# A change to a kernel

A Trainium2 kernel in Tile. Each change is traced through the code before it is run; then its result is given, and at the end why.

## The inputs

From the reference program:

~~~python
D_MODEL = 1024
BATCH = 1
SEQ = 512
DEPTH = 1
SSM_GROUP = 16
SSM_WIDTH = D_MODEL // 2
SSM_GROUPS = SSM_WIDTH // SSM_GROUP
SSM_STATE = 64
CONV_WIDTH = D_MODEL
CONV_K = 3
D_FF = 4 * D_MODEL
NORM_EPS = 1e-6
DT_MIN = 1e-3
DT_MAX = 1e-1
SPLIT_SIZES = (SSM_WIDTH, CONV_WIDTH, CONV_WIDTH, CONV_WIDTH, D_MODEL, D_MODEL)
IN_COLS = sum(SPLIT_SIZES)
SPLIT_POINTS = tuple(int(v) for v in np.cumsum(SPLIT_SIZES)[:-1])
CTX_LEN = 256
GRID_W = 64
MIX_W = D_MODEL
F_W = MIX_W // 2
F_GROUPS = 4
F_GROUP_W = F_W // F_GROUPS
DN_W = MIX_W - F_W
DN_HEADS = 4
DK = DN_W // DN_HEADS
DV = DN_W // DN_HEADS
QK_W = DN_HEADS * DK
V_W = DN_HEADS * DV
CONV_CH = 2 * QK_W + V_W
W_IN = F_W + CONV_CH + V_W + 4 * DN_HEADS
CHUNK = 64
N_GROUPS = 4
EXPERTS_PER_GROUP = 8
N_EXPERTS = N_GROUPS * EXPERTS_PER_GROUP
TOP_K = 2
D_EXPERT = D_MODEL // 2
MOE_BLOCK = 128
EPS = 1e-6
_drawn_inputs = setup_inputs
def setup_inputs(seed=0):
    out = dict(first_inputs(seed))
    for name, value in second_inputs(seed + 1).items():
        if name != "x":
            out[name + "_2"] = value
    return out
def setup_inputs(seed=0):
    import zlib
    import numpy as np
    out = dict(_drawn_inputs(seed))
    spreads = {}
    factors = {'lam_re': 64.0,
     'lam_im': 30.208,
     'log_dt': 28.752,
     'ssm_b_re': 39.779,
     'ssm_b_im': 31.544,
     'ssm_c_re': 38.712,
     'ssm_c_im': 40.552,
     'conv_b': 4.546,
     'norm_mlp_g': 2.725,
     'ctx_2': 5.347,
     'c_ctx_2': 8.0,
     'b_mod_2': 4.131,
     'norm1_g_2': 7.313,
     'onorm_g_2': 8.0,
     'norm2_g_2': 4.418,
     'b_group_2': 8.0,
     'b_router_2': 25.938,
     'final_g_2': 8.456}
    for name, (base, spread) in spreads.items():
        noise = np.random.default_rng([zlib.crc32(name.encode()), seed]).standard_normal(out[name].shape)
        drawn = base * np.exp(spread * noise) if base else spread * noise
        out[name] = __import__('jax').numpy.asarray(drawn.astype(out[name].dtype))
    for name, factor in factors.items():
        out[name] = (out[name] * factor).astype(out[name].dtype)
    return out
~~~

## The kernel

This version passes the check below. Parts that the changes do not touch are left out, as marked.

~~~python
import math
import numpy as np
from contextlib import ExitStack
from functools import partial
import concourse.bass as bass
from concourse import mybir
F32 = mybir.dt.float32
F32R = mybir.dt.float32r
BF16 = mybir.dt.bfloat16
I32 = mybir.dt.int32
AF = mybir.ActivationFunctionType
ALU = mybir.AluOpType
PSUM = bass.MemoryType.PSUM
P = 128
D = 1024
T = 512
# ... lines 17 to 22 left out
INLINE = 2
# ... lines 24 to 27 left out
def consts_np():
    f32 = np.float32
    p = np.arange(P)
    q = p % 64
    j64 = np.arange(64)
    j32 = np.arange(32)
    parts = {}
    parts["ident"] = np.eye(P)
    same = (p[:, None] // 64) == (p[None, :] // 64)
    parts["triF"] = same & (p[:, None] <= p[None, :])
    parts["triB"] = same & (p[:, None] >= p[None, :])
    parts["same"] = same
    parts["triS"] = p[:, None] < p[None, :]
    parts["mS0"] = j64[None, :] < q[:, None]
    parts["mS1"] = j64[None, :] > q[:, None]
    parts["mI0"] = j64[None, :] >= q[:, None]
    parts["mI1"] = j64[None, :] <= q[:, None]
    odd = (p // 32) % 2
    parts["qm"] = np.stack([odd - 1.0, -1.0 * odd, 1.0 - odd, odd], 1)
    parts["pm"] = np.stack([(p // 16) % 2 == 0, (p // 16) % 2 == 1], 1)
# ... lines 48 to 54 stand in the diff
        cols += v.shape[1]
    out["c_pack"] = np.concatenate([v.astype(f32) for v in parts.values()], 1)
    def cs(num, den):
        a = 2 * np.pi * ((num % den).astype(np.float64)) / den
        return np.cos(a).astype(f32), np.sin(a).astype(f32)
    c, s = cs(p[:, None] * p[None, :], P)
    out["c_dft1"] = np.concatenate([c, s], 1)
    t = np.arange(256)
    d2 = np.zeros((P, 2, 2, 2, 256), f32)
# ... lines 64 to 71 left out
class Kern:
    def __init__(self, tc, es, ins):
# ... lines 74 to 76 left out
        self.chunk = 0
# ... lines 78 to 81 left out
    def pool(self, name, bufs=1, space=None, es=None, **kw):
        es = es or self.es
        if space is None:
            return es.enter_context(self.tc.tile_pool(name=name, bufs=bufs, **kw))
        return es.enter_context(self.tc.tile_pool(name=name, bufs=bufs, space=space, **kw))
# ... lines 87 to 97 left out
    def weights(self, w, r0, kt, c0, cols):
# ... lines 99 to 102 left out
        for c in range(0, cols, P):
            H = self.wp.tile([P, 8, P], F32R, tag="wh", bufs=2, name=self.nm("wh"))
            L = self.wp.tile([P, 8, P], F32R, tag="wl", bufs=2, name=self.nm("wl"))
            nc.scalar.copy(H[:, :kt], W[:, :kt, c:c + P])
            self.lsub.tensor_sub(L[:, :kt], W[:, :kt, c:c + P], f(H[:, :kt]))
            yield H, L
    def accH(self, ps, H, aH, aL, k, sl=slice(None)):
        self.nc.tensor.matmul(ps, H[:, k], aH[:, k, sl], start=(k == 0), stop=False)
        self.nc.tensor.matmul(ps, H[:, k], aL[:, k, sl], start=False, stop=False)
    def acc3(self, ps, H, L, aH, aL, kt, sl=slice(None), begun=False):
# ... lines 113 to 117 left out
    def dense(self, w, aH, aL, consume, c0, ncols, r0=0, kt=8, fill=0, begun=()):
        m = 0
        for c in range(c0, c0 + ncols, 256):
            for H, L, *b in begun[m:] or self.weights(w, r0, kt, c, 256):
                ps = b[0] if b else self.pp.tile([P, T], F32, tag="acc", bufs=3, name=self.nm("acc"))
# ... lines 123 to 126 left out
    def split(self, src, H, L):
        self.nc.scalar.copy(H, src)
        self.nc.vector.tensor_sub(L, src, f(H))
    def rsqrt(self, out, v, w, q, scale, eps):
        V = self.nc.vector
        V.tensor_scalar(w, v, scale * 64 / 9, eps * 64 / 9, op0=ALU.mult, op1=ALU.add)
        V.tensor_scalar(out.bitcast(I32), w.bitcast(I32), -0.5, 1597463007.0, op0=ALU.mult, op1=ALU.add)
# ... lines 134 to 136 left out
        V.scalar_tensor_tensor(out, q, 5.0, out, op0=ALU.add, op1=ALU.mult)
        V.tensor_mul(q, out, out)
        V.scalar_tensor_tensor(q, q, -4.5 / 64, w, op0=ALU.mult, op1=ALU.mult)
        V.scalar_tensor_tensor(out, q, 1.5, out, op0=ALU.add, op1=ALU.mult)
# ... lines 141 to 144 left out
    def spread(self, ps, r, nt):
        nc = self.nc
        pt = self.pp.tile([P, T], F32, tag="tp", bufs=1, name=self.nm("tp"))
        nc.tensor.transpose(pt[:nt, :P], r, self.ident)
        rt = self.cp.tile([4, P], F32, tag="rt", bufs=2, name=self.nm("rt"))
        nc.vector.tensor_copy(rt[:nt], pt[:nt, :P])
        for t in range(nt):
            nc.tensor.matmul(ps[:, t * P:(t + 1) * P], self.ident[:nt, t:t + 1].broadcast_to([nt, P]), rt[:nt],
# ... lines 153 to 155 left out
    def exp_small(self, pool, out, x, shape, tag):
# ... lines 157 to 160 left out
        ki = pool.tile(shape, I32, tag=tag + "i", name=self.nm("ei"))
# ... lines 162 to 179 left out
    def setup(self):
# ... lines 181 to 189 left out
        ni = COFF["ident"][1]
        assert COFF["ident"][0] == 0
        nc.gpsimd.dma_start(pk[:, :ni], ins["c_pack"][:, :ni])
        self.c = {k: pk[:, o:o + n] for k, (o, n) in COFF.items()}
        self.ident = self.c["ident"]
# ... lines 195 to 197 left out
    def vectors(self):
# ... lines 199 to 218 left out
        ni = COFF["ident"][1]
# ... lines 220 to 226 left out
        pt = self.pp.tile([P, T], F32, tag="tp", bufs=1, name=self.nm("tp"))
        nc.tensor.transpose(pt[:, :32], lr, self.ident[:32, :32])
        nc.vector.tensor_copy(self.lam, pt[:, :32])
        tes.close()
    def transpose(self, out, in_, eng=None):
        nc = self.nc
        pt = self.pp.tile([P, T], F32, tag="tp", bufs=1, name=self.nm("tp"))
        nc.tensor.transpose(pt[:, :P], in_, self.ident)
        (eng or nc.vector).tensor_copy(out, pt[:, :P])
# ... lines 236 to 240 left out
    def to_cols(self, xt, take):
        for k in range(KD):
            pt = self.pp.tile([P, T], F32, tag="acc", bufs=3, name=self.nm("acc"))
            for t in range(4):
                self.nc.tensor.transpose(pt[:, t * P:(t + 1) * P], xt[:, t, k * P:(k + 1) * P], self.ident)
# ... lines 246 to 264 left out
    def s5_prep(self, kp, sp):
# ... lines 266 to 272 left out
        for g2 in range(2):
            src = ins["log_dt"][0].rearrange("(j g) -> g j", g=2)[g2:g2 + 1, :]
            nc.sync.dma_start(ldt[64 * g2:64 * g2 + 64, :], src.to_broadcast([64, 16]))
        V = nc.vector
# ... lines 277 to 281 left out
        V.tensor_scalar(k, k, MAGIC, None, op0=ALU.subtract)
# ... lines 283 to 289 left out
        V.tensor_scalar(q, r, 0.25, None, op0=ALU.mult)
# ... lines 291 to 295 left out
        V.scalar_tensor_tensor(s4, s4, 1.0, q, op0=ALU.add, op1=ALU.mult)
# ... lines 297 to 301 left out
        V.tensor_scalar(c4, c4, 1.0, None, op0=ALU.add)
# ... lines 303 to 331 left out
        abB = ab.unsqueeze(1).broadcast_to(FS)
        V.tensor_tensor(fa, abB, f(ph).unsqueeze(2).broadcast_to(FS), op=ALU.mult)
        V.tensor_scalar(fb, fa, MAGIC, MAGIC, op0=ALU.add, op1=ALU.subtract)
        V.tensor_sub(fa, fa, fb)
        V.tensor_tensor(fb, abB, pl.unsqueeze(2).broadcast_to(FS), op=ALU.mult)
# ... lines 337 to 348 left out
        qrB, qiB = (a.unsqueeze(2).broadcast_to(BS) for a in (qr, qi))
# ... lines 350 to 373 left out
    def s5(self, sp, u, zH, zL):
        nc = self.nc
        V, G = nc.vector, nc.gpsimd
        S = [P, T]
        def t(tag, bufs=1):
            return sp.tile(S, F32, tag=tag, bufs=bufs, name=self.nm(tag))
        st = {}
        for j in range(16):
            fr = t("fr")
            n = t("m1")
            V.tensor_tensor(fr.rearrange("p (a b) -> p a b", b=16),
                            self.fa[:, j, :32].unsqueeze(2).broadcast_to([P, 32, 16]),
# ... lines 386 to 435 left out
    def block1(self):
        nc, ins = self.nc, self.ins
        V, A = nc.vector, nc.scalar
        B = [P, KD, T]
# ... lines 440 to 465 left out
        cH = ap_.tile(B, F32R, tag="D", name="cH")
        cL = ap_.tile(B, F32R, tag="E", name="cL")
        cw, cb = self.v["conv_w"], self.v["conv_b"]
# ... lines 469 to 507 left out
        lp = tp = self.pool("late", es=aes)
# ... lines 509 to 511 left out
            s = tp.tile([P, T], F32, tag="sg", bufs=2, name=self.nm("sg"))
# ... lines 513 to 520 left out
        mH = ap_.tile(B, F32R, tag="D", name="mH")
        mL = ap_.tile(B, F32R, tag="E", name="mL")
        def take_gs(m, ps):
            s = tp.tile([P, T], F32, tag="sg", bufs=2, name=self.nm("sg"))
# ... lines 525 to 528 left out
        self.dense(w_in, xH, xL, take_gs, 3584, D, fill=1)
# ... lines 530 to 533 left out
        self.hT = hT = hp.tile(B, F32, tag="hT", name="hT")
# ... lines 535 to 548 left out
                s = tp.tile([P, T], F32, tag="sg", bufs=2, name=self.nm("sg"))
# ... lines 550 to 564 left out
            fH = ap_.tile(B, F32R, tag="D", name=self.nm("fH"))
            fL = ap_.tile(B, F32R, tag="E", name=self.nm("fL"))
            def take_f(m, ps):
                r = tp.tile([P, T], F32, tag="sg", bufs=2, name=self.nm("sg"))
# ... lines 569 to 573 left out
                ps = self.pp.tile([P, T], F32, tag="acc", bufs=3, name=self.nm("acc"))
                nc.tensor.matmul(ps, self.ones, sq, start=True, stop=True)
                w = tp.tile([P, T], F32, tag="sg", bufs=2, name=self.nm("sg"))
# ... lines 577 to 579 left out
                s = tp.tile([P, T], F32, tag="sg", bufs=2, name=self.nm("sg"))
# ... lines 581 to 587 left out
                            s = tp.tile([P, T], F32, tag="sg", bufs=2, name=self.nm("sg"))
# ... lines 589 to 670 left out
    def gates(self, dp, aH, aL, nt, ps=None):
        nc = self.nc
        V, A = nc.vector, nc.scalar
# ... lines 674 to 676 left out
            ps = self.pp.tile([P, T], F32, tag="acc", bufs=3, name=self.nm("acc"))
# ... lines 678 to 680 left out
        pt = self.pp.tile([P, T], F32, tag="tp", bufs=1, name=self.nm("tp"))
# ... lines 682 to 684 left out
        def t_(n):
            return dp.tile(S, F32, tag=n, name=self.nm(n))
# ... lines 687 to 692 left out
        A.activation(e, e, AF.Ln, bias=1.0)
        V.scalar_tensor_tensor(g, gx, 0.0, e, op0=ALU.max, op1=ALU.add)
        V.tensor_tensor(g, g, self.ea.unsqueeze(1).broadcast_to(S), op=ALU.mult)
        V.tensor_scalar(g, g, -1.0, None, op0=ALU.mult)
        return beta, g
    def delta(self, dp, nt, kT, k_tok, v_tok, beta, g, qT, Sb, fresh, E, oT):
        nc = self.nc
        V, A, M = nc.vector, nc.scalar, nc.tensor
# ... lines 701 to 705 left out
        def t_(tag, shape, dt=F32, bufs=1):
            return dp.tile(shape, dt, tag=tag, bufs=bufs, name=self.nm(tag))
# ... lines 708 to 711 left out
        ps = q_("gc")
# ... lines 713 to 721 left out
        V.tensor_tensor(egl, gl_ps, gc, op=ALU.subtract)
# ... lines 723 to 726 left out
        pt = self.pp.tile([P, T], F32, tag="tp", bufs=1, name=self.nm("tp"))
# ... lines 728 to 752 left out
        A.activation(Zf, Zf, AF.Exp, scale=-1.0)
# ... lines 754 to 819 left out
        D = {0: x1[:, :HT], 1: x2[:, HT:NI]}
# ... lines 821 to 828 left out
        for step in range(2):
            res = [q_("cp") for _ in range(nb2)]
            for i in range(NI):
                d, a = divmod(i, HT)
                for par in range(2):
                    src = slice(64 * par + 32 * (1 - d), 64 * par + 32 * (1 - d) + 32)
# ... lines 835 to 857 left out
        for d in range(2):
            u4 = U[:, d].rearrange("p (h t) j -> p h t j", t=nt)
            def sc(a):
# ... lines 861 to 963 left out
        ps = self.pp.tile([P, T], F32, tag="tp", bufs=1, name=self.nm("tp"))
# ... lines 965 to 967 left out
        pt = self.pp.tile([P, T], F32, tag="q", bufs=4, name=self.nm("pt"))
# ... lines 969 to 972 left out
        pt = self.pp.tile([P, T], F32, tag="tp", bufs=1, name=self.nm("tp"))
# ... lines 974 to 978 left out
        pt = self.pp.tile([P, T], F32, tag="tp", bufs=1, name=self.nm("tp"))
# ... lines 980 to 984 left out
        V, A = nc.vector, nc.scalar
# ... lines 986 to 1026 left out
            ps = self.pp.tile([P, T], F32, tag="acc", bufs=3, name=self.nm("acc"))
# ... lines 1028 to 1052 left out
    def x_path(self):
        nc, ins = self.nc, self.ins
        V, A, M, Q = nc.vector, nc.scalar, nc.tensor, nc.gpsimd
        B = [P, KD, T]
        nt = 4
        hT, hp = self.hT, self.hp
# ... lines 1059 to 1068 left out
            return self.pp.tile([P, T], F32, tag="acc", bufs=3, name=self.nm("acc"))
# ... lines 1070 to 1073 left out
        ps = acc_()
# ... lines 1075 to 1083 left out
        r1, e_ = (self.cp.tile([P, 4], F32, name=n) for n in ("r1", "s1"))
# ... lines 1085 to 1087 left out
        first = [(*hl, acc_()) for hl in self.weights(w, 0, 8, 1024, 256)]
# ... lines 1089 to 1108 left out
        def conv(tile_i, ps, out):
# ... lines 1110 to 1118 left out
            for n in range(nt_):
                A.activation(dg[:, n], self.ident, AF.Copy, scale=cols[n])
# ... lines 1121 to 1123 left out
        def behind(i, end):
            last = []
            def take(m, ps):
                y = y_()
                conv(i + m, ps, y)
                if last:
                    end(*last.pop())
                last.append((m, y))
                if m == 3:
                    end(*last.pop())
            return take
        def end_k(m, y):
            A.activation(y, y, AF.Silu)
            self.unit(y, kT[:, m], k_tok, nt, m)
        sq_ = dp.tile([P, 16], F32, name="ssq")
        def end_q(m, y):
            A.activation(qT[:, m], y, AF.Silu)
# ... lines 1141 to 1144 left out
        def end_v(m, y):
            A.activation(y, y, AF.Silu)
            self.tok(y, v_tok, nt, m)
        beta, g = self.gates(dp, xH, xL, nt, gps)
        self.rsqrt(r1, e_, *self.small4()[1:], 1.0 / D, 1e-6)
        pb = self.pp.tile([P, T], F32, tag="q", bufs=4, name=self.nm("bc"))
        self.spread(pb, r1, nt)
        for k in range(KD):
            V.scalar_tensor_tensor(hT[:, k], hT[:, k], gF[:, k:k + 1], pb, op0=ALU.mult, op1=ALU.mult)
        nc.scalar.dma_start(x2d, hT)
        E = hp.tile([P, 8, T], F32, tag="hT", name="E")
        late, Sb = {}, [self.S0]
        def oT_():
            late["o"] = dp.tile([P, 4, T], F32, tag="qT", name="oT")
            Sb.append(dp.tile([P, 8, P], F32, tag="pad0", name="S1"))
# ... lines 1160 to 1166 left out
        def take_z(m, ps):
            A.activation(zd[:, m], ps, AF.Silu)
        takes = {"k": (1024, behind(4, end_k)), "q": (512, behind(0, end_q)), "z": (2048, take_z),
                 "v": (1536, behind(8, end_v))}
        for part in ORDER.split():
            if len(part) == 3:
                c0, take = takes[part[0]]
                m0 = int(part[1])
                self.dense(w, xH, xL, lambda m, ps: take(m0 + m, ps), c0 + P * m0, P * int(part[2]),
                           begun=first if part[:2] == "k0" else ())
# ... lines 1177 to 1188 left out
        self.dense(w, xH, xL, lambda m, ps: A.copy(fT[:, m], ps), 0, 512)
# ... lines 1190 to 1196 left out
        for m in range(4):
# ... lines 1198 to 1202 left out
            for b in range(2):
# ... lines 1204 to 1211 left out
                A.copy(FH[:, 2 * b:2 * b + 2], pv)
# ... lines 1213 to 1238 left out
        on = self.v["onorm_g_2"]
        r, w_, q_ = self.small4(16)
        for t in range(nt):
            sq = y_()
            A.activation(sq, o_tok[:, t], AF.Square)
            V.tensor_reduce(w_[:, 4 * t:4 * t + 4], sq.rearrange("p (h e) -> p h e", h=4), axis=mybir.AxisListType.X,
# ... lines 1245 to 1248 left out
        for t in range(nt):
            o4 = o_tok[:, t].rearrange("p (h e) -> p h e", h=4)
            V.tensor_tensor(o4, o4, r[:, 4 * t:4 * t + 4].unsqueeze(2).broadcast_to([P, 4, P]), op=ALU.mult)
        for h in range(4):
            pt = self.pp.tile([P, T], F32, tag="q", bufs=4, name=self.nm("ot"))
            for t in range(nt):
                M.transpose(pt[:, t * P:(t + 1) * P], o_tok[:, t, h * P:(h + 1) * P], self.ident)
# ... lines 1256 to 1266 left out
        self.acc = rp.tile([P, 4, D], F32, name="x3")
# ... lines 1268 to 1272 left out
        gd = self.dr.tile([2, D], F32, name="gd")
# ... lines 1274 to 1279 left out
        ps = self.pp.tile([P, T], F32, tag="tp", bufs=1, name=self.nm("tp"))
        for k in range(KD):
            M.matmul(ps[:, :36], mx[:, 24 + k:25 + k].broadcast_to([P, P]), self.wr[:, k], start=(k == 0), stop=(k == KD - 1))
        V.tensor_add(self.br, self.br, ps[:, :36])
        V.tensor_tensor(self.wr, self.wr, G2.unsqueeze(2).broadcast_to([P, 8, 36]), op=ALU.mult)
        lt_ps = self.pp.tile([P, T], F32, tag="q", bufs=4, name="lt")
        def take_2(m, ps):
# ... lines 1287 to 1296 left out
            if m % 4 == 3:
                for t in range(4):
                    ps = self.pp.tile([P, T], F32, tag="q", bufs=4, name=self.nm("x3"))
                    for k in range(4):
                        M.transpose(ps[:, k * P:(k + 1) * P], hs[m - 3 + k][:, t * P:(t + 1) * P], self.ident)
                    A.copy(self.acc[:, t, P * (m - 3):P * (m + 1)], ps)
        self.dense(ins["w_out_2"][0], mO, mOl, take_2, 0, D, r0=512, kt=4)
        ps = acc_()
# ... lines 1305 to 1310 left out
    def route(self, lt_ps, r2):
        nc, ins = self.nc, self.ins
        V, A, M = nc.vector, nc.scalar, nc.tensor
        rp = self.rp
        self.xmd = self.dr.tile([T + 1, D], F32, name="xmd")
        es = ExitStack()
        self.ew.append(self.pool("ewb", reuse_waits="tile"))
        self.lp = lp = self.pool("lists")
        self.rank = lp.tile([P, 4, 32], F32, name="rank")
        self.vals = vals = lp.tile([P, 4, 16, 6], F32R, name="vals")
        self.toks = lp.tile([P, 4, 2], F32R, name="toks")
        self.extra = lp.tile([1, 33], I32, name="extra")
        self.both = lp.tile([1, 16], I32, name="both")
# ... lines 1324 to 1328 left out
        for h in range(2):
            A.copy(lt[:, 256 * h:256 * h + 256], lt_ps[64 * h:64 * h + 36, :256])
        lg_ps = self.pp.tile([P, T], F32, tag="tp", bufs=1, name="lg")
        for t in range(4):
            M.transpose(lg_ps[:, 36 * t:36 * t + 36], lt[:, t * P:(t + 1) * P], self.ident[:36, :36])
        for t in range(4):
            A.activation(self.rows[t].rearrange("q (h k p) -> q h k p", h=2, k=4),
                         self.acc[:, t].rearrange("q (h p k) -> q h k p", h=2, k=4), AF.Copy, scale=r2[:, t:t + 1])
# ... lines 1337 to 1341 left out
        def t_(*shape, dt=F32):
            cnt[0] += 1
            return xp.tile([P, *shape], dt, name=f"rt{cnt[0]}")
        L = t_(4, 36)
        V.tensor_tensor(L, lg_ps[:, :144].rearrange("p (t c) -> p t c", c=36),
                        r2.unsqueeze(2).broadcast_to([P, 4, 36]), op=ALU.mult)
        V.tensor_tensor(L, L, self.br.unsqueeze(1).broadcast_to([P, 4, 36]), op=ALU.add)
        X = mybir.AxisListType.X
        iota = self.c["iota"]
        def bc(a, n):
            return a.unsqueeze(2).broadcast_to([P, 4, n])
        def first_max(a, n):
            m, q, pm, oh = t_(4), t_(4, n), t_(4), t_(4, n)
            V.tensor_reduce(m, a, axis=X, op=ALU.max)
            V.tensor_tensor(q, a, bc(m, n), op=ALU.is_equal)
            V.scalar_tensor_tensor(q, q, -100.0, iota[:, :n].unsqueeze(1).broadcast_to([P, 4, n]),
                                   op0=ALU.mult, op1=ALU.add)
            V.tensor_reduce(pm, q, axis=X, op=ALU.min)
            V.tensor_tensor(oh, q, bc(pm, n), op=ALU.is_equal)
            return m, oh
        def softmax(a, m, n):
# ... lines 1363 to 1365 left out
            V.tensor_reduce(s, e, axis=X, op=ALU.add)
# ... lines 1367 to 1369 left out
        def pick(e, oh, n):
            q, s = t_(4, n), t_(4)
            V.tensor_mul(q, e, oh)
            V.tensor_reduce(s, q, axis=X, op=ALU.add)
# ... lines 1374 to 1378 left out
        ogB = og.unsqueeze(3).broadcast_to(S4)
        V.tensor_tensor(el, L[:, :, 4:].rearrange("p t (g e) -> p t g e", g=4), ogB, op=ALU.mult)
        V.tensor_reduce(elg, el.rearrange("p t g e -> p t e g"), axis=X, op=ALU.add)
# ... lines 1382 to 1386 left out
        def spread(a, b):
            V.tensor_tensor(a.rearrange("p t (g e) -> p t g e", g=4), ogB, b.unsqueeze(2).broadcast_to(S4), op=ALU.mult)
        V.tensor_add(oh12, o1, o2)
        spread(mk, oh12)
        V.tensor_copy(self.toks, self.c["tok"].unsqueeze(2).broadcast_to([P, 4, 2]))
        V.tensor_copy(vals[:, :, :, 0], self.c["tok"].unsqueeze(2).broadcast_to([P, 4, 16]))
# ... lines 1393 to 1403 left out
        V.tensor_scalar(ov, ov, MAGIC, MAGIC, op0=ALU.add, op1=ALU.subtract)
        V.tensor_scalar(ov, ov, 0.0, None, op0=ALU.max)
        V.tensor_copy(self.extra[:, :32], ov)
        V.tensor_reduce(q, ov, axis=X, op=ALU.max)
# ... lines 1408 to 1420 left out
        V.tensor_tensor(w12, o1, bc(p1, 8), op=ALU.mult)
        V.tensor_tensor(e2, o2, bc(p2, 8), op=ALU.mult)
# ... lines 1423 to 1425 left out
        v4 = vals.rearrange("p t (b a) v -> p t a b v", a=2)
# ... lines 1427 to 1429 left out
        V.tensor_scalar(tk, self.c["tok"], -float(T), None, op0=ALU.add)
        V.tensor_tensor(d2, s4[:, :, :, 0], s4[:, :, :, 1], op=ALU.add)
        for a in range(2):
            V.scalar_tensor_tensor(v4[:, :, a, :, 1], d2[:, :, a], float(T), bc(tk, 8), op0=ALU.mult, op1=ALU.add)
# ... lines 1434 to 1439 left out
    def moe(self, out):
        nc, ins, tc = self.nc, self.ins, self.tc
        V, A, M = nc.vector, nc.scalar, nc.tensor
        X = mybir.AxisListType.X
        mp = self.pool("moe", reuse_waits="tile")
        pp = self.pool("mps", space=PSUM)
        acc = self.acc
        wg, wu, wd = (ins[f"w_{n}_2"][0] for n in ("gate", "up", "down"))
        iota = self.c["iota"]
        r1 = self.rp.tile([P, 4, 512], F32, tag="h3a", name="moe1")
# ... lines 1450 to 1456 stand in the diff
            return pp.tile([P, 512], F32, tag=tag, bufs=bufs, name=self.nm(tag))
        def expert(i):
            return i % 4 * 8 + i // 4
        def chunk(name, dt=F32):
            c = self.chunk % NW
            self.chunk += 1
            return self.ew[c >= NA].tile([P, 2048], dt, tag=f"ew{c}", name=self.nm(name))
        def load(i):
            e = expert(i)
            ts = []
            for w, k0, n in ((wu, 0, 4), (wg, 0, 4), (wu, 4, 4), (wg, 4, 4), (wd, 0, 2), (wd, 2, 2)):
                tl = chunk("ew")
                if UNGATED < self.chunk <= NW:
                    A.copy(tl[0:1, 0:1], go)
                nc.sync.dma_start(tl.rearrange("p (k c) -> p k c", k=n),
                                  w[e, k0 * P:(k0 + n) * P].rearrange("(k p) c -> p k c" if n == 2 else "(p k) c -> p k c", p=P))
                ts.append(tl.rearrange("p (k c) -> p k c", k=n))
            return ts
        def onehot(p):
            oh = t_("oh", [P, 4, P], F32R, 2, self.lp)
            V.tensor_tensor(oh.rearrange("p t (e s) -> p t e s", e=2),
                            iota[:, :64].unsqueeze(1).unsqueeze(1).broadcast_to([P, 4, 2, 64]),
                            ranks(p).unsqueeze(3).broadcast_to([P, 4, 2, 64]),
                            op=ALU.is_equal)
            return oh
        def per_slot(oh, v):
            pw = p_("cb", 3)
            for t in range(4):
                M.matmul(pw[:, :v.shape[-1]], oh[:, t], v[:, t], start=(t == 0), stop=(t == 3))
            return pw
# ... lines 1487 to 1493 stand in the diff
            return idx
        def listed(pw, n, tag):
            w = t_("wv" + tag, [P, 2, 3], F32, 4)
            V.tensor_scalar(w[:, :, 0:3:2], pw[:, 0:2].unsqueeze(1).broadcast_to([P, 2, 2]), float(T), None, op0=ALU.add)
            V.tensor_reduce(w[:, :, 1], pw[:, 2:6].rearrange("p (e v) -> p e v", e=2), axis=X, op=ALU.add)
            for b in range(0, P, 2 * n):
                V.tensor_copy(w[b + n:b + 2 * n, 0], w[b:b + n, 0])
                V.tensor_copy(w[b:b + n, 1], w[b + n:b + 2 * n, 1])
# ... lines 1502 to 1518 stand in the diff
            return w, targets(w, 64, "")
        def columns():
            for hf in range(2):
                ps = p_("xt", 2)
                for k in range(4):
                    kk = 4 * hf + k
                    M.transpose(ps[:, k * P:(k + 1) * P], xt[:, kk * P:(kk + 1) * P], self.ident)
                for k in range(4):
# ... lines 1527 to 1533 stand in the diff
                if k >= start:
                    for fn in between[:3 if k < 6 else 1 if k == 6 else 0]:
                        fn()
                        between.remove(fn)
# ... lines 1538 to 1553 stand in the diff
            dn = p_("dn", 1)
            for q in range(4):
                for j in range(2):
                    M.matmul(dn[64 * j:64 * j + 64], hT[:, q], ws[4 + q // 2][:, q % 2, 512 * j:512 * j + 512],
                             start=(q == 0), stop=(q == 3), tile_position=(0, 64 * j), skip_group_check=True)
            self.turn = 4 - self.turn
            y = r1[:, self.turn]
            V.scalar_tensor_tensor(y, dn, wsl, m5, op0=ALU.mult, op1=ALU.mult)
            return y
        def down(ws, hT, wsl, idf, yy, tag=""):
            y = outputs(ws, hT, wsl)
            for j in range(2):
                cs = slice(512 * j, 512 * j + 512)
                a, b = slice(64 * j, 64 * j + 64), slice(64 - 64 * j, P - 64 * j)
                A.copy(yy[a, cs], y[a])
                V.tensor_sub(yy[b, cs], y[a], f(yy[a, cs]))
            oT = t_("oh" + tag, [P, T], F32R) if tag else t_("oh", [P, T], F32R, 2, self.lp)
            V.tensor_scalar(oT, iota, idf, None, op0=ALU.is_equal)
            return oT, yy
        def combined(es):
            def part(j, t):
                cs = slice(512 * j, 512 * j + 512)
                ps = p_("cb", 3)
                for n, (oT, yy) in enumerate(es):
                    M.matmul(ps, oT[:, t * P:(t + 1) * P], yy[:, cs], start=(n == 0), stop=(n == len(es) - 1))
                V.tensor_add(acc[:, t, cs], acc[:, t, cs], ps)
            return [partial(part, j, t) for j in range(2) for t in range(4) if es]
        def places(rank, o, n, tag):
            oh = t_("oh" + tag, [P, 4, P], F32R)
            ne = rank.shape[2]
            rk = t_("rk" + tag, [P, 4, ne])
            V.tensor_scalar(rk, rank, -float(o), None, op0=ALU.add)
            S_ = [P, 4, ne, n]
            for r in range(0, P, ne * n):
                V.tensor_tensor(oh[:, :, r:r + ne * n].rearrange("p t (e s) -> p t e s", e=ne),
                                iota[:, :n].unsqueeze(1).unsqueeze(1).broadcast_to(S_),
                                rk.unsqueeze(3).broadcast_to(S_), op=ALU.is_equal)
# ... lines 1591 to 1597 stand in the diff
                M.transpose(ps[:, 64 * k:64 * k + 64], xt1[r:r + 64, k * P:k * P + P], self.ident[r:r + 64, r:r + 64])
            return ps
        def normed(ps, xb):
            S_ = [P, 8, 64]
            V.tensor_tensor(xb, ps.rearrange("p (k s) -> p k s", k=8), self.gs[:, 0].unsqueeze(2).broadcast_to(S_), op=ALU.mult)
            V.tensor_tensor(xb, xb, self.gs[:, 1].unsqueeze(2).broadcast_to(S_), op=ALU.add)
            return xb
        def block_up(ws, xb, h):
            gu = p_("dn", 1)
            for k in range(8):
                for o in range(4):
                    j, c = divmod(o, 2)
                    M.matmul(gu[32 * o:32 * o + 32, :256], xb[:, k, 32 * h:32 * h + 32],
                             ws[2 * (k // 4) + j][:, k % 4, 256 * c:256 * c + 256],
                             start=(k == 0), stop=(k == 7), tile_position=(0, 32 * o), skip_group_check=True)
            sb, hb = (t_(n, [P, 256])[:64] for n in ("sb", "hb"))
            A.activation(sb, gu[64:, :256], AF.Silu)
            V.tensor_mul(hb, gu[:64, :256], sb)
            return hb
        def block_down(ws, w, hb, h, sx):
            pt = p_("tr", 1)
            for c in range(2):
                M.transpose(pt[:, c * 64:c * 64 + 64], hb[:, c * P:c * P + P], self.ident[:64, :64])
            hT = t_("hTb", [P, 4, 32])
            V.tensor_copy(hT.rearrange("p (c h) s -> p h c s", h=2), pt[:, :P].rearrange("p (h c s) -> p h c s", h=2, c=2))
            dn = p_("dn", 1)
            for q in range(4):
                for o in range(4):
                    M.matmul(dn[32 * o:32 * o + 32, :256], hT[:, q], ws[4 + q // 2][:, q % 2, 256 * o:256 * o + 256],
# ... lines 1627 to 1629 left out
            if sx is not None:
                scatter(sx, yb, 4)
                return
            yH = t_("hb", [P, 256], F32R)
            A.copy(yH, yb)
            for o in range(4):
                cs, a = slice(256 * o, 256 * o + 256), slice(32 * o, 32 * o + 32)
                A.copy(yyb[32 * h:32 * h + 32, cs], yb[a])
                V.tensor_sub(yyb[64 + 32 * h:96 + 32 * h, cs], yb[a], f(yH[a]))
        def more(p, pw):
            idx, w = index(pw, "1"), listed(pw, 32, "1")
            at = t_("at", [P, 1], bufs=3)
            V.tensor_scalar(at, pw[:, 0:1], float(T), None, op0=ALU.add)
            nx = nc.values_load(self.both[0:1, p:p + 1], min_val=0, max_val=28,
                                engines=[mybir.EngineType.Pool])
            with tc.If(nx > 0):
                gather(xt1[:64], idx[:64])
            return w, at, targets(w, 32, "1") if p < 15 else None
        def further(pw):
            w = listed(pw, 64, "2")
            idx = t_("idx2", [64, 2], I32, 2, self.lp)
            V.tensor_copy(idx, w[:64, :, 0])
            return idx, w
        def rows2(far, h):
            gather(xt1[64:], far[0][:, h:h + 1])
# ... lines 1655 to 1663 stand in the diff
            return nc.values_load(self.extra[0:1, e:e + 1], min_val=0, max_val=14, **kw)
        def longer(i, ws, nx, first, xb, far):
            w, sx = first[0], first[2]
            if sx is not None:
                sx = sx[:, i % 2:i % 2 + 1]
            with tc.If(nx > 0):
                with tc.If(nx > 1) as more_:
                    hb = block_up(ws, xb, i % 2)
                    wide_up(ws)
                    block_down(ws, w[:, i % 2], hb, i % 2, sx)
                    wide_down(ws, far[1][:, i % 2])
                    with ExitStack() as ies:
                        for b in range(1, INLINE):
                            ies.enter_context(tc.If(nx > 1 + 2 * b))
                            far = further(per_slot(places(ranks(i // 2), 96 + 64 * b, 64, "b"), vals(i // 2)))
                            rows2(far, i % 2)
                            wide_up(ws)
                            wide_down(ws, far[1][:, i % 2])
                with more_.Else():
                    block_down(ws, w[:, i % 2], block_up(ws, xb, i % 2), i % 2, sx)
# ... lines 1684 to 1686 left out
        with tc.high_priority():
            ohs = [onehot(p) for p in range(2)]
            pw = per_slot(ohs[0], self.toks)
            gather(xt, index(pw, ""))
            go = t_("go", [1, 1])
            A.copy(go, xt[0:1, 0:1])
        w0 = listed(per_slot(ohs[0], vals(0)), 64, "")
        wv = [(w0, targets(w0, 64, ""))]
        nc.scalar.dma_start(m5[:64], self.mod5[:, :512].to_broadcast([64, 512]))
        nc.scalar.dma_start(m5[64:], self.mod5[:, 512:].to_broadcast([64, 512]))
# ... lines 1697 to 1699 left out
        yyb, yx = t_("yyb", [P, D], F32R), t_("rows3", [P, D], F32R, pool=self.rp)
        for j in range(2):
            V.tensor_scalar(yyb[:, 512 * j:512 * j + 512], iota, 0.0, None, op0=ALU.mult)
            A.activation(xt1[:, 512 * j:512 * j + 512], iota, AF.Copy, scale=0.0)
        columns()
        oh1, oh2 = places(ranks(0), 64, 32, "b"), places(ranks(0), 96, 64, "2")
        firsts, far = [], None
        def ahead():
            nonlocal far
# ... lines 1709 to 1715 stand in the diff
            if h == 0 and p < 14:
                oh = onehot(p + 2)
# ... lines 1718 to 1750 stand in the diff
                else:
                    pw2 = per_slot(oh2, vals(p + 1))
            w, sx = wv[p]
            if p < 15:
# ... lines 1755 to 1761 stand in the diff
            elif i == 29:
# ... lines 1763 to 1796 stand in the diff
                cs = slice(512 * j, 512 * j + 512)
                parts[4 * j + t]()
                A.activation(sq[:, cs], acc[:, t, cs], AF.Square, accum_out=s2[:, t, j:j + 1])
            if t % 2:
                ss, r, w, q = (mp.tile([P, 2], F32, name=f"f{n}{t}") for n in "srwq")
                V.tensor_add(ss, s2[:, t - 1:t + 1, 0], s2[:, t - 1:t + 1, 1])
                self.rsqrt(r, ss, w, q, 1.0 / D, 1e-6)
                rr[t - 1], rr[t] = r[:, 0:1], r[:, 1:2]
        for t in range(4):
            a = acc[:, t]
# ... lines 1807 to 1809 left out
            else:
                V.scalar_tensor_tensor(a, a, rr[t], fg, op0=ALU.mult, op1=ALU.mult)
            (nc.sync, nc.scalar)[t % 2].dma_start(out[t * P:(t + 1) * P, :], a)
    def run(self, out):
        self.ppes = ExitStack()
# ... lines 1815 to 1821 stand in the diff
        self.ppes.close()
        self.moe(out)
_INS = ["x", "norm_mix_g", "w_in", "b_in", "lam_re", "lam_im", "log_dt", "ssm_b_re", "ssm_b_im", "ssm_c_re",
        "ssm_c_im", "ssm_d", "w_glu_a", "w_glu_b", "conv_w", "conv_b", "w_conv_out", "w_out", "norm_mlp_g", "w_ff1",
        "w_ff2", "norm_final_g", "c_2", "ctx_2", "c_ctx_2", "w_mod_2", "b_mod_2", "norm1_g_2", "w_in_2", "conv_w_2",
# ... lines 1827 to 1832 left out
def kernel(**inputs):
# ... lines 1834 to 1838 left out
    data = {n: np.ascontiguousarray(inputs[n]) for n in _INS}
    data.update(CONSTS)
    for name, a in data.items():
        arrays[f"in_{name}_dram"] = a
        ins[name] = nc.dram_tensor(f"in_{name}_dram", a.shape, mybir.dt.from_np(a.dtype), kind="ExternalInput").ap()
# ... lines 1844 to 1848 left out
~~~

## The check

Each version is built for the chip and then run in the instruction-level simulator with its race detector on. The run must end, and the outputs must be finite and agree with the reference within bounds. A version can fail by a data race, a semaphore race, a deadlock, NaN or inf, wrong values, a read of memory that it has not written, or a refusal by the build. The simulator fills memory that was never written with NaN and refuses most reads of bytes that still belong to an earlier tile. Tile gives a tile its slot at its first write; tiles of one tag take their slots in the order in which the code first writes them, while other ready work may be reordered; a deadlock over slots is found when the kernel is built.

## Change 1, to the kernel above

~~~diff
--- before.py
+++ after.py
@@ -48,7 +48,7 @@
     parts["ab"] = np.tile(np.concatenate([np.arange(32) * 16, np.arange(16)]), (P, 1))
     parts["iota"] = np.tile(np.arange(T), (P, 1))
     parts["tok"] = np.stack([p + P * t - T for t in range(4)], 1)
-    parts["sc"] = np.stack([4 * T + p // 64, 2 * (p % 64), 8 * T + p // 32, 4 * (p % 32)], 1)
+    parts["sc"] = np.stack([4 * T + p // 64, 8 * T + p // 32], 1)
     out, off, cols = {}, {}, 0
     for k, v in parts.items():
         off[k] = (cols, v.shape[1])
@@ -1450,7 +1450,7 @@
         yr = self.rp.tile([P, 2, D], F32R, tag="h3b", name="moey")
         xt, xs, xt1 = (self.rp.tile([P, D], F32, tag=f"rows{t}", name=f"moe2{t}") for t in range(3))
         xs = xs.rearrange("p (k s) -> p k s", k=8)
-        m5, sg, hid = r1[:, 0], r1[64:, 2], r1[:64, 2]
+        m5 = r1[:, 0]
         def t_(tag, shape, dt=F32, bufs=1, pool=mp):
             return pool.tile(shape, dt, tag=tag, bufs=bufs, name=self.nm(tag))
         def p_(tag, bufs):
@@ -1487,7 +1487,7 @@
         def gather(out_, idx):
             nc.gpsimd.indirect_dma_start(
                 out=out_, out_offset=None, in_=self.xmd,
-                in_offset=bass.IndirectOffsetOnAxis(ap=idx, axis=0))
+                in_offset=bass.IndirectOffsetOnAxis(ap=idx, axis=0), bounds_check=T - 1, oob_is_err=False)
         def index(pw, tag):
             idx = t_("idx" + tag, [P, 1], I32, 2, self.lp)
             V.tensor_scalar(idx, pw[:, 0:1], float(T), None, op0=ALU.add)
@@ -1502,17 +1502,16 @@
             return w
         def targets(w, n, tag):
             m = P // n
-            base, own = (self.c["sc"][:, m - 2 + i:m - 1 + i] for i in range(2))
-            q, a = (t_(x + tag, [P, 2]) for x in ("tq", "ta"))
+            a = t_("ta" + tag, [P, 2])
             sx = t_("sx" + tag, [P, 2], I32, 4)
-            V.scalar_tensor_tensor(q, w[:, :, 2], float(T), own.broadcast_to([P, 2]), op0=ALU.is_equal, op1=ALU.mult)
             V.tensor_scalar(a, w[:, :, 2], -float(T), float(m), op0=ALU.add, op1=ALU.mult)
-            V.scalar_tensor_tensor(sx, a, base, q, op0=ALU.add, op1=ALU.add)
+            V.tensor_scalar(sx, a, self.c["sc"][:, m // 2 - 1:m // 2], None, op0=ALU.add)
             return sx
         def scatter(sx, src, m):
             nc.gpsimd.indirect_dma_start(
                 out=self.yd.rearrange("r (m c) -> (r m) c", m=m),
-                out_offset=bass.IndirectOffsetOnAxis(ap=sx, axis=0), in_=src, in_offset=None)
+                out_offset=bass.IndirectOffsetOnAxis(ap=sx, axis=0), in_=src, in_offset=None,
+                bounds_check=2 * T * m - 1, oob_is_err=False)
         def fetch(pw):
             gather(xt, index(pw, ""))
             w = listed(pw, 64, "")
@@ -1527,7 +1526,7 @@
                     kk = 4 * hf + k
                     A.activation(xs[:, kk], ps[:, k * P:(k + 1) * P], AF.Identity, scale=self.gs[:, 0, kk:kk + 1],
                                  bias=self.gs[:, 1, kk:kk + 1])
-        def gate_up(ws, xs, s0, tag="gu", bufs=1, between=(), start=4):
+        def gate_up(ws, xs, s0, gh, tag="gu", bufs=1, between=(), start=4):
             gu = p_(tag, bufs)
             between = list(between)
             for k in range(8):
@@ -1538,16 +1537,16 @@
                 for j in range(2):
                     M.matmul(gu[64 * j:64 * j + 64], xs[:, k, s0:s0 + 64], ws[2 * (k // 4) + j][:, k % 4],
                              start=(k == 0), stop=(k == 7), tile_position=(0, 64 * j), skip_group_check=True)
-            A.activation(sg, gu[64:], AF.Silu)
-            V.tensor_mul(hid, gu[:64], sg)
+            A.activation(gh[64:], gu[64:], AF.Silu)
+            V.tensor_mul(gh[:64], gu[:64], gh[64:])
             for fn in between:
                 fn()
-        def hidden(first=V.tensor_copy):
+        def hidden(gh, put=V.tensor_copy):
             pt = p_("tr", 1)
             for q in range(4):
-                M.transpose(pt[:, q * 64:(q + 1) * 64], hid[:, q * P:(q + 1) * P], self.ident[:64, :64])
+                M.transpose(pt[:, q * 64:(q + 1) * 64], gh[:64, q * P:(q + 1) * P], self.ident[:64, :64])
             hT = t_("hT", [P, 4, 64])
-            for q, put in ((0, first), (2, V.tensor_copy)):
+            for q in (0, 2):
                 put(hT[:, q:q + 2], pt[:, 64 * q:64 * q + 128].rearrange("p (k s) -> p k s", k=2))
             return hT
         def outputs(ws, hT, wsl):
@@ -1591,7 +1590,8 @@
             return oh
         def ranks(p):
             return self.rank[:, :, expert(2 * p):expert(2 * p) + 9:8]
-        xb1 = r1[:, 3].rearrange("p (k s) -> p k s", k=8)
+        gh, gh2 = r1[:, 2], t_("gh2", [P, 512])
+        xb1 = t_("xb1", [P, 8, 64])
         def prepare(r):
             ps = p_("xt", 2)
             for k in range(8):
@@ -1655,9 +1655,9 @@
         def vals(p):
             return self.vals[:, :, p]
         def wide_up(ws):
-            gate_up(ws, normed(prepare(64), t_("xb2", [P, 8, 64])), 0, "cb", 3)
+            gate_up(ws, normed(prepare(64), t_("xb2", [P, 8, 64])), 0, gh2, "cb", 3)
         def wide_down(ws, w):
-            for fn in combined([down(ws, hidden(), w[:, 1:2], w[:, 0:1], yx, "b")]):
+            for fn in combined([down(ws, hidden(gh2), w[:, 1:2], w[:, 0:1], yx, "b")]):
                 fn()
         def length(i, **kw):
             e = expert(i)
@@ -1709,7 +1709,25 @@
             wv.append(fetch(per_slot(ohs[1], vals(1))))
             firsts.append(more(0, per_slot(oh1, vals(0))))
             far = further(per_slot(oh2, vals(0)))
-        pair = []
+        def read_back(tl, t):
+            for j in range(2):
+                V.tensor_add(acc[:, t], acc[:, t], tl[:, j])
+        def longest():
+            last = 1 + 2 * INLINE
+            with tc.If(most > last):
+                for i in range(32):
+                    nx = length(i)
+                    with tc.If(nx > last):
+                        ws = load(i)
+                        rc = t_("rc", [P, 4, 2])
+                        V.tensor_scalar(rc, ranks(i // 2), -32.0 * last, None, op0=ALU.add)
+                        with tc.For_i(last, nx, 2):
+                            V.tensor_scalar(rc, rc, -64.0, None, op0=ALU.add)
+                            far = further(per_slot(places(rc, 0, 64, "b"), vals(i // 2)))
+                            rows2(far, i % 2)
+                            wide_up(ws)
+                            wide_down(ws, far[1][:, i % 2])
+        pair, back = [], []
         nx = length(0, engines=engs)
         for i in range(32):
             p, h = divmod(i, 2)
@@ -1718,33 +1736,32 @@
             ws = load(i)
             if i == 31:
                 for t in range(4):
-                    tl = chunk("yd").rearrange("p (c d) -> p c d", c=2)
-                    nc.sync.dma_start(tl, self.yd[:2 * T].rearrange("(c t p) d -> t p c d", c=2, p=P)[t])
-                    for j in range(2):
-                        V.tensor_add(acc[:, t], acc[:, t], tl[:, j])
+                    back.append(chunk("yd").rearrange("p (c d) -> p c d", c=2))
+                    nc.sync.dma_start(back[t], self.yd.rearrange("(c t p) d -> t p c d", c=2, p=P)[t])
+                longest()
+                for t in range(2):
+                    read_back(back[t], t)
             if i:
                 with tc.If(length(i, engines=[mybir.EngineType.Pool]) > 1):
                     rows2(far, h)
             if h and p < 15:
                 oh2 = places(ranks(p + 1), 96, 64, "2")
-            if h == 0 and 0 < p < 15:
-                oh1 = places(ranks(p + 1), 64, 32, "b")
-            gate_up(ws, xs, 64 * h, between=combined(pair) if i == 31 else [] if i else [ahead],
-                    start=4 if i else 1)
+            gate_up(ws, xs, 64 * h, gh, between=[] if i else [ahead], start=4 if i else 1)
             if i == 0:
                 with tc.If(length(0, engines=[mybir.EngineType.Pool]) > 1):
                     rows2(far, 0)
-                oh1 = places(ranks(1), 64, 32, "b")
+                xb = normed(prepare(0), xb1)
             nx0, nx = nx, length(i + 1, engines=engs) if i < 31 else None
-            pw = pw1 = pw2 = None
-            if h == 0:
+            longer(i, ws, nx0, firsts[p], xb, far)
+            if h == 0 and p < 15:
+                oh1 = places(ranks(p + 1), 64, 32, "b")
+            pw = pw1 = pw2 = ps = None
+            if h and p < 15:
+                columns()
                 ps = prepare(0)
-            else:
-                if p < 15:
-                    columns()
                 if p < 14:
                     pw = per_slot(oh, vals(p + 2))
-            hT = hidden(V.tensor_copy if h else A.copy)
+            hT = hidden(gh, A.copy)
             if p < 15:
                 if h == 0:
                     pw1 = per_slot(oh1, vals(p + 1))
@@ -1755,7 +1772,7 @@
                 scatter(sx[:, h:h + 1], outputs(ws, hT, w[:, h, 1:2]), 2)
             else:
                 pair.append(down(ws, hT, w[:, h, 1:2], w[:, h, 0:1], yr[:, h]))
-            if h == 0:
+            if ps:
                 xb = normed(ps, xb1)
             if pw:
                 wv.append(fetch(pw))
@@ -1763,34 +1780,20 @@
                 nc.scalar.dma_start(xt, ins["final_g_2"].rearrange("(a d) -> a d", a=1).to_broadcast([P, D]))
             if pw1:
                 firsts.append(more(p + 1, pw1))
-            now = far
             if pw2:
                 far = further(pw2)
-            if i == 31:
+            if i == 29:
                 most = nc.values_load(self.extra[0:1, 32:33], min_val=0, max_val=14)
-            longer(i, ws, nx0, firsts[p], xb, now)
             if i == 31:
                 ob = t_("oh2", [P, T], F32R)
                 V.tensor_scalar(ob, iota, firsts[p][1], None, op0=ALU.is_equal)
                 pair.append((ob, yyb))
+                for t in range(2, 4):
+                    read_back(back[t], t)
         mes.close()
-        last = 1 + 2 * INLINE
-        with tc.If(most > last):
-            for i in range(32):
-                nx = length(i)
-                with tc.If(nx > last):
-                    ws = load(i)
-                    rc = t_("rc", [P, 4, 2])
-                    V.tensor_scalar(rc, ranks(i // 2), -32.0 * last, None, op0=ALU.add)
-                    with tc.For_i(last, nx, 2):
-                        V.tensor_scalar(rc, rc, -64.0, None, op0=ALU.add)
-                        far = further(per_slot(places(rc, 0, 64, "b"), vals(i // 2)))
-                        rows2(far, i % 2)
-                        wide_up(ws)
-                        wide_down(ws, far[1][:, i % 2])
         fg, sq = xt, xs.rearrange("p k s -> p (k s)")
         s2 = mp.tile([P, 4, 2], F32, name="s2")
-        parts = combined(pair[1:])
+        parts = combined(pair)
         rr = [None] * 4
         for t in range(4):
             for j in range(2):
@@ -1815,7 +1818,7 @@
         self.es.enter_context(self.ppes)
         self.dr = self.pool("dram", space=bass.MemoryType.DRAM)
         self.mod5 = self.dr.tile([1, D], F32, name="mod5")
-        self.yd = self.dr.tile([2 * T + 64, D], F32, name="yd")
+        self.yd = self.dr.tile([2 * T, D], F32, name="yd")
         self.setup()
         self.block1()
         self.x_path()
~~~

### Trace

1. Hunks in order.
- `c["sc"]`: 4 columns become 2.
- `m5 = r1[:, 0]`: `sg` and `hid` go.
- `gather`: bound T-1, out-of-range indices tolerated.
- `targets`: a tensor_scalar replaces the sum with `q`.
- `scatter`: bound 2*T*m-1.
- `gate_up` and `hidden` take a `gh` buffer; `gh` is `r1[:, 2]`, `gh2` and `xb1` are new moe tiles.
- `read_back` and `longest` are defined. At i=31 `longest()` runs after `load(31)` and the four "yd" chunks.
- `longer` moves ahead of `hidden`; `oh1`, `prepare(0)` and `normed` move.
- `most` is loaded at i=29. The long loop after `mes.close()` goes. `combined(pair)` is whole at the end. `yd` shrinks to 2T rows.

2. Targets for m=2 and m=4. `listed` gives w[:,:,2] = pw[:,1] + T. A filled slot has pw[:,1] = choice*T + token - 2T, so `(w - T)*m` = m*(choice*T + token) - 2T*m. With m=2 this adds 4T + p//64, giving 2*(row) + half. With m=4 it adds 8T + p//32, giving 4*(row) + quarter. An empty slot has w=T, a=0 and sx = 2048 or 2049 for m=2, with bound 2047; for m=4 it is 4096 to 4099 with bound 4095. Column index m//2-1 is 0 and 1, matching the two columns. The dump rows are no longer addressed, so `yd` at 1024 rows suffices for the scatters. The zero fill of `yd`, if any, is in left-out lines.

3. The gather bound. An empty slot has idx = 0 + 512 = 512, and the bound is 511. Such a row of `xt` is not written. Previously it received row 512 of `xmd`. Who writes those rows of `xt` before `columns()` transposes all 128? `xt1` is filled by `A.activation(xt1..., scale=0.0)`, but no printed line fills `xt`. With 1024 assignments over 32 experts, half of a 128-slot gather is empty on average. Lines 1684 to 1686 are left out and might hold a fill. The place remains an open runtime risk: stale bytes of the earlier "rows0" tile. If those bytes are finite and the read is permitted, the weight 0 and the skipped scatter make them harmless.

4. `gh`. `A.activation(gh[64:], gu[64:])` and `V.tensor_mul(gh[:64], gu[:64], gh[64:])` use the same bytes as the old `sg` and `hid`. One input is PSUM and one SBUF, so there are not two SBUF inputs in different quadrants. Now `longer` stands between `gate_up` and `hidden(gh)`. Does it overwrite `gh`? `wide_up` writes `gh2`, `block_up` writes "sb" and "hb", and `outputs` writes `r1[:, self.turn]` with turn = 4 - turn. The initial value is left out; a pair 1 and 3 leaves slot 2 alone. `xb1` has its own tile, so slot 3 no longer aliases it.

5. The `xb` and `oh1` order. At i=0, `xb = normed(prepare(0), xb1)` precedes `longer(0)`, and `ahead` has already gathered `xt1[:64]` for pair 0. Then `oh1` for pair 1 is built and `more(1, pw1)` gathers pair 1. At i=1 `longer(1)` uses the old `xb`, then `columns()`, `prepare(0)` and `normed` make pair 1's. At i=28 (p=14, h=0) `more(15)` gathers; at i=29 `prepare(0)` serves p=15; at i=30 and 31 ps is None and `xb` stays. Tag "ohb" has one slot: the previous `oh1` is read by `per_slot` before the next `longer`, so no holder is left. `far` at odd i is passed before `further(pw2)` rebinds it, which makes `now` needless.

6. PSUM: cb 3, xt 2, tr 1, dn 1, gu 1 make eight banks as before. `ps` holds one "xt" slot from `prepare(0)` to `normed`, with no other "xt" tile between. `if ps:` tests the same kind of object as `if pw:`.

7. `longest()` and the names. `far` and `nx` are assigned inside the function, so they are local and the outer pair-15 `far` survives. `most` is loaded at i=29, before i=31. "idx2" has two slots: the outer `far[0]` holds one, and the inner tiles can take the other in turn. That tag alone does not block.

8. `longest()` and the weight chunks. `chunk` uses `tag=f"ew{c}"`, c = self.chunk % NW, with no bufs argument, so these slots depend on the pool's count; pool `bufs` defaults to 1 in `self.pool`, and the "ewb" pool is opened that way. At i=31 the order in the code is:
   - `ws = load(31)`: six chunks, say c0 to c0+5 modulo NW;
   - four `chunk("yd")` tiles in `back`: c0+6 to c0+9;
   - `longest()`: 32 times `ws = load(i)`, 192 chunks;
   - after it `read_back(back[0..1])`, `rows2(far, 1)`, `gate_up(ws, ...)`, `longer(31, ws, ...)`, `outputs(ws, ...)`, and finally `read_back(back[2..3])`.

   NW is not printed. A chunk is 2048*4 = 8 KiB per partition, so at most 28 fit in 224 KiB. The 192 chunks of `longest` therefore visit every tag several times, including all ten that hold `ws` of expert 31 and `back`. The `tc.If` bodies are unrolled when traced, so this holds whatever `most` is at run time.

9. Can the later readers be scheduled ahead of the If to free the slots? A tile is released only after all its accessors. Follow `back[0]`: its reader is `V.tensor_add(acc[:, t], acc[:, t], tl[:, j])`, traced after `longest`. Inside `longest`, `wide_down` runs `combined`, which does `V.tensor_add(acc[:, t, cs], ...)` for all t. The later read of `acc` must follow that write. So `back[0]` is freed only after `longest`, while a load inside `longest` needs `back[0]`'s slot for its first write.

10. Second, independent cycle through `ws`. `longer(31)` reads `ws` in `wide_up(ws)` together with `xt1[64:]` as written by `rows2(far, 1)`. That gather must follow the `rows2` and `prepare(64)` of `longest` on the same bytes. So `ws` cannot be released before `longest` ends, and `longest` cannot write its chunks before `ws` is released. An If block is scheduled as one unit, so nothing from outside can run in its middle either.

11. Was this cycle absent before? The old block stood after the loop and after `mes.close()`. All `tl` adds and every use of `ws` for i=31 were traced earlier, so each tag was free when the 192 loads came. In the old i=31 code, `tl` was consumed immediately after its DMA.

12. Tail: `combined(pair)` now reads both "oh" tiles of the lists pool, which has two slots, and no later `onehot` is made since p < 14 ends at i=26. `yr[:, 0]` and `yr[:, 1]` are separate. That place is sound.

13. Weighing. The slot cycle of steps 8 to 10 is independent of data and schedule and is met when the kernel is built. The unfilled rows of `xt` in step 3 could only appear in a later run. The forecast is a deadlock over the `ew` slots, with `longest()` waiting for tiles whose readers wait for `longest()`.

Verdict before the run: it deadlocks (chance of passing: 6 in 100).

### Result

The version deadlocked.

~~~text
DeadlockException: Deadlock detected!
Tile ew_3638_23736 (needed by I-23710, BassTileConditionalBlock from kernel.py::1717) is waiting for a slot of tag 'ew6' of pool 'ewb' (bufs=1); all of that tag's slots are held by ew_3623_23690.
If the tiles on a line above must be live at the same time, raise bufs= for their tag or give some of them another tag.
  line 1848, in kernel: with tile.TileContext(nc) as tc:
~~~

## Trying a fix

Step 10 found it: ew_3623 is likely the first chunk of `load(31)`, and ew_3638 the sixth of `longest()`'s first load; conditional block I-23710 waits for their one `ew6` slot. `longest()` can be traced where no live `ws` or `back` chunk spans it: before `load(31)`.

~~~diff
--- before.py
+++ after.py
@@ -1734,4 +1734,6 @@
             if h == 0 and p < 14:
                 oh = onehot(p + 2)
+            if i == 31:
+                longest()
             ws = load(i)
             if i == 31:
@@ -1739,5 +1741,4 @@
                     back.append(chunk("yd").rearrange("p (c d) -> p c d", c=2))
                     nc.sync.dma_start(back[t], self.yd.rearrange("(c t p) d -> t p c d", c=2, p=P)[t])
-                longest()
                 for t in range(2):
                     read_back(back[t], t)
~~~

Before `load(31)` every reader of an older chunk is already traced, so the conditional block can take all `ew` slots in turn, and `load(31)` and `back` follow it. The outer `far` leaves one of two "idx2" slots free, and `xb1`, `gh` and `gh2` do not clash. Step 3 remains the larger risk: the bounded first gather may leave stale bytes of an earlier tile in rows of `xt`. Chance of passing: 52 in 100.

The patched version deadlocked.

~~~text
DeadlockException: Deadlock detected!
Tile wv2_3633_23742 (needed by I-23690, BassTileConditionalBlock from kernel.py::1717) is waiting for a slot of tag 'wv2' of pool 'moe' (bufs=4); only 1 of that tag's slots is held (by wv2_3559_23265), but this control-flow block can't start until as many are free as its body uses.
If the tiles on a line above must be live at the same time, raise bufs= for their tag or give some of them another tag.
  line 1849, in kernel: with tile.TileContext(nc) as tc:
~~~

### A second try, on top of the first

The first fault is gone: no `ew` tag is named, but it hid another. I-23690, the `If` of line 1717, needs wv2_3633 and cannot start until as many slots as its body uses are free; wv2_3559 holds one of four. That holder is the outer `far`, made by `further(pw2)` at i=29 and read by `rows2(far, h)` and `longer` at i=31, after `longest()`. The 32 bodies call `further` under the same tags, so all four are wanted, and both of "idx2" likewise. A repair must keep the outer `far` and free the block: separate tags do so, since moving the call would still meet `far` or a live `ws`. The bounded first gather (step 3) also leaves rows of `xt` without a printed first write, so `xt` gets the zero fill that `xt1` has.

~~~diff
--- before.py
+++ after.py
@@ -1646,7 +1646,7 @@
                 gather(xt1[:64], idx[:64])
             return w, at, targets(w, 32, "1") if p < 15 else None
-        def further(pw):
-            w = listed(pw, 64, "2")
-            idx = t_("idx2", [64, 2], I32, 2, self.lp)
+        def further(pw, tag="2"):
+            w = listed(pw, 64, tag)
+            idx = t_("idx" + tag, [64, 2], I32, 2, self.lp)
             V.tensor_copy(idx, w[:64, :, 0])
             return idx, w
@@ -1687,4 +1687,6 @@
         with tc.high_priority():
             ohs = [onehot(p) for p in range(2)]
+            for j in range(2):
+                A.activation(xt[:, 512 * j:512 * j + 512], iota, AF.Copy, scale=0.0)
             pw = per_slot(ohs[0], self.toks)
             gather(xt, index(pw, ""))
@@ -1724,5 +1726,5 @@
                         with tc.For_i(last, nx, 2):
                             V.tensor_scalar(rc, rc, -64.0, None, op0=ALU.add)
-                            far = further(per_slot(places(rc, 0, 64, "b"), vals(i // 2)))
+                            far = further(per_slot(places(rc, 0, 64, "b"), vals(i // 2)), "3")
                             rows2(far, i % 2)
                             wide_up(ws)
~~~

The block now draws on "wv3" and "idx3", which nothing outside holds; its other tags ("rc", "ohb", "rkb", "xb2", "hT", "cb", "xt", "tr") have no holder read after it. The six new slots take a few bytes per partition each, before padding. The fill makes every row of `xt` finite before the bounded gather. Left over are the SBUF total, which is not printed, registers held across the block, and rows of `yd` that only left-out lines could fill. Chance of passing: 66 in 100.

The patched version passed the check.

The run confirms that the block can be ordered with `longest()` before `load(31)` and its own tags; on a chip it was not run. The fault is cured; `load(31)` now follows that block. The zero fill of `xt`, a guess at left-out lines, and "idx3" were not tested alone. "since moving the call would still meet `far` or a live `ws`" is too broad: after the loop neither is live, so the place before `load(31)` that the first try names is not the only one. Of the outer `far`, the tile under "wv2" is `far[1]`, which only `longer` reads at i=31; `rows2` reads `far[0]`. The second try's list of the block's other tags leaves out "dn" and the `ew` tags, which have no holder read after the block either.

## Why change 1 failed

Two rules decide: the first message shows the first at work, and the second message states the second. A tile keeps its slot until all its accessors are done, so a reader that must follow a block cannot free a slot for it. A control-flow block whose body uses none of the tiles that hold a tag's slots also starts only when as many of that tag's slots are free as its body uses, at most all that the tag has, so one outer holder can stop it. Before the change the block stood after the loop, where `ws` and `far` had been read for the last time.

On a chip. The build stops while the instructions are being ordered, so no program exists and nothing reaches a chip.

The trace in hindsight. Steps 8 and 10 decided the first deadlock, and their account of the held weight chunk holds. Step 9's cycle through `back[0]` and `acc` is real by the code but was not the one reported. The trace did not derive NW; the spacing of the names in the message makes 15 likely, so the first inner load already collides at its sixth chunk.

Step 7 is where the trace fell short. It let the inner tiles of "idx2" take turns in the slot beside the outer `far[0]`, and did not look at `far[1]` under "wv2". The second run shows that a block wants its slots free before it starts, so "That tag alone does not block" does not follow. Whether "idx2" alone would block was not run. Step 11 checked the chunks in the old place, but not `far`, which was also spent there.

Step 3's doubt about `xt` is not settled by these runs: both deadlocks came before any execution, and the patched version fills `xt` first.

To carry over. When a control-flow block is moved ahead of the last readers of live tiles that its body does not use, count for each tag the slots that its body uses, at most all that the tag has, against the slots that those tiles leave free. Where too few are free, check whether one of those readers must follow the block; if so, the block may never start.
